# A change to a kernel

A Trainium2 kernel in Tile for eight cores. Each change is traced through the code before it is run; then its result is given, and at the end why.

## The inputs

From the reference program:

~~~python
D_MODEL = 1024
BATCH = 1
SEQ = 512
DEPTH = 2
DN_HEADS = 4
DN_HEAD_DIM = 128
DN_WIDTH = DN_HEADS * DN_HEAD_DIM
DN_CONV = 4
DN_CHUNK = 64
SWA_HEADS = 8
SWA_HEAD_DIM = 64
SWA_WIDTH = SWA_HEADS * SWA_HEAD_DIM
DILATED_CONFIGS = ((128, 1), (512, 4), (2048, 16))
ATTN_BLOCK = 128
ROPE_THETA = 500000.0
ROPE_DIM = SWA_HEAD_DIM // 4
D_MIX = DN_WIDTH + SWA_WIDTH
IN_SPLITS = (3 * DN_WIDTH, DN_WIDTH, DN_HEADS, DN_HEADS, SWA_WIDTH, SWA_WIDTH, SWA_WIDTH)
IN_WIDTH = sum(IN_SPLITS)
D_FF = 2816
FFN_CONV = 3
NORM_EPS = 1e-6
kernel_name = "hymba_style_deltanet_dilated_swa_convglu"
_drawn_inputs = setup_float32
def setup_float32(seed: int = 0) -> dict:
    key = jax.random.key(0)
    ks = jax.random.split(key, 16)
    f32 = jnp.float32
    def normal(k, shape, scale):
        return jax.random.normal(k, shape, f32) * scale
    def gain(k, shape):
        return 1.0 + 0.02 * jax.random.normal(k, shape, f32)
    x = normal(ks[0], (BATCH, SEQ, D_MODEL), 1.0)
    pre_mix_norm = gain(ks[1], (DEPTH, D_MODEL))
    w_in = normal(ks[2], (DEPTH, D_MODEL, IN_WIDTH), D_MODEL ** -0.5)
    dn_conv = normal(ks[3], (DEPTH, DN_CONV, 3 * DN_WIDTH), DN_CONV ** -0.5)
    dn_a_log = jnp.log(jax.random.uniform(ks[4], (DEPTH, DN_HEADS), f32, 1.0, 16.0))
    dt = jnp.exp(jax.random.uniform(ks[5], (DEPTH, DN_HEADS), f32, math.log(1e-3), math.log(1e-1)))
    dn_dt_bias = dt + jnp.log(-jnp.expm1(-dt))
    dn_out_norm = gain(ks[6], (DEPTH, DN_HEAD_DIM))
    w_out = normal(ks[7], (DEPTH, D_MIX, D_MODEL), D_MIX ** -0.5)
    post_mix_norm = gain(ks[8], (DEPTH, D_MODEL))
    pre_ffn_norm = gain(ks[9], (DEPTH, D_MODEL))
    ffn_up = normal(ks[10], (DEPTH, D_MODEL, 2 * D_FF), D_MODEL ** -0.5)
    ffn_conv = normal(ks[11], (DEPTH, FFN_CONV, 2 * D_FF), FFN_CONV ** -0.5)
    ffn_conv_bias = normal(ks[12], (DEPTH, 2 * D_FF), 0.02)
    ffn_down = normal(ks[13], (DEPTH, D_FF, D_MODEL), D_FF ** -0.5)
    post_ffn_norm = gain(ks[14], (DEPTH, D_MODEL))
    return {"x": x, "pre_mix_norm": pre_mix_norm, "w_in": w_in, "dn_conv": dn_conv,
            "dn_a_log": dn_a_log, "dn_dt_bias": dn_dt_bias, "dn_out_norm": dn_out_norm,
            "w_out": w_out, "post_mix_norm": post_mix_norm, "pre_ffn_norm": pre_ffn_norm,
            "ffn_up": ffn_up, "ffn_conv": ffn_conv, "ffn_conv_bias": ffn_conv_bias,
            "ffn_down": ffn_down, "post_ffn_norm": post_ffn_norm}
def setup_float32(seed=0):
    import zlib
    import numpy as np
    out = dict(_drawn_inputs(seed))
    spreads = {}
    factors = {'post_ffn_norm': 3.162}
    for name, (base, spread) in spreads.items():
        noise = np.random.default_rng([zlib.crc32(name.encode()), seed]).standard_normal(out[name].shape)
        drawn = base * np.exp(spread * noise) if base else spread * noise
        out[name] = __import__('jax').numpy.asarray(drawn.astype(out[name].dtype))
    for name, factor in factors.items():
        out[name] = (out[name] * factor).astype(out[name].dtype)
    return out
def setup_inputs():
    return {k: jnp.asarray(v).astype(jnp.bfloat16) for k, v in setup_float32(0).items()}
~~~

## The kernel

This version passes the check below. Parts that the changes do not touch are left out, as marked.

~~~python
import numpy as np
import ml_dtypes
import concourse.bass as bass
from concourse import mybir
BF = mybir.dt.bfloat16
F32 = mybir.dt.float32
ALU = mybir.AluOpType
ACT = mybir.ActivationFunctionType
G8 = [list(range(8))]
EPS = 1e-6
MESH = ("core_a", "core_b", "hbm")
KQ, KK, KV, KZ, KBQ, KBK, KBV, KBA, WC = 0, 128, 256, 384, 512, 576, 640, 704, 712
TW = 259
DFF = 2816
FL = 352
LEVELS = [1, 2, 4, 8, 16, 32, 64]
def input_shard_spec():
    return {"x": (None, MESH, None), "ffn_down": (None, MESH, None)}
def _consts():
    i = np.arange(128)
    ident = np.eye(128)
    levels = []
# ... lines 23 to 33 left out
    pos = np.arange(512, dtype=np.float64)
# ... lines 35 to 47 left out
    mult = ((d >= 0) & (d <= 128)).astype(int) + ((d >= 0) & (d % 4 == 0)) + ((d >= 0) & (d % 16 == 0))
    bias = np.where(mult > 0, 8.0 * np.log(np.maximum(mult, 1)), -240000.0)
# ... lines 50 to 54 left out
def kernel(tc, ins, outs):
# ... lines 56 to 60 left out
    E = mybir.EngineType
# ... lines 62 to 64 left out
    class wk:
        @staticmethod
        def tile(shape, dt, name, tag=None):
            tag = tag or alias.get(name, name)
            return wkp.tile(shape, dt, name=name, tag=tag, bufs=4 if tag in ("ge", "cv") else 2 if tag in two else 1)
    def sm(w, name, dt=F32):
        return smp.tile([128, w], dt, name=name, tag=name, bufs=1)
    def ps(tag, shape, dt=F32, name="ps"):
        return psp.tile(shape, dt, name=name, tag=tag)
    def bc(ap, shape):
        return ap.to_broadcast(shape)
    def dep(inst, on):
        tc.add_manual_dep(inst.ins, on.ins.name, mybir.DependencyInfo(mybir.DependencyClass.Sync, mybir.DependencyReason.DATA), reason="load pacing")
        return inst
    V, T, G = nc.vector, nc.tensor, nc.gpsimd
    class A:
        log = []
    def _logged(f):
        def g(*a, **k):
            r = f(*a, **k)
            if len(a) > 2 and a[2] in (ACT.Exp, ACT.Tanh):
                A.log.append(r.ins.name)
            return r
        return g
    for _n in ("activation", "copy", "preload_act_table_set"):
        setattr(A, _n, staticmethod(_logged(getattr(nc.scalar, _n))))
    A.dma_start = staticmethod(nc.scalar.dma_start)
    def nosync(inst, names):
        for n in names:
            tc.add_manual_dep(inst.ins, n, mybir.DependencyInfo(mybir.DependencyClass.NoSync, mybir.DependencyReason.DATA), reason="table order")
    def manual():
        m = tc.manual_schedule(engines={E.PE, E.Activation, E.DVE, E.SP})
        m.__enter__()
        return m
    def done(m):
        m.__exit__(None, None, None)
    NLE, EXPT, GELU = "natural_log_exp_and_others", "exp_and_others", "gelu_apprx_tanh_and_others"
    if True:
        man = manual()
        A.preload_act_table_set(NLE)
        x_own = cst.tile([64, 1024], BF, name="x_own")
        nc.sync.dma_start(out=x_own[:], in_=ins["x"][0])
        c0d, c1d, c2d, c3d, cfd = (nc.inline_tensor(a, name=n) for a, n in ((c0n, "c0"), (c1n, "c1"), (c2n, "c2"), (c3n, "c3"), (cfn, "cf")))
        c0 = cst.tile(list(c0n.shape), BF, name="c0")
        A.dma_start(out=c0[:], in_=c0d[:, :])
        nrm_n0 = cst.tile([16, 128], BF, name="nrm_n0")
        nrm_n = cst.tile([48, 128], BF, name="nrm_n")
        norms = ("pre_mix_norm", "post_mix_norm", "pre_ffn_norm", "post_ffn_norm")
        A.dma_start(out=nrm_n0[:], in_=ins[norms[0]].rearrange("l (k p) -> (l k) p", p=128))
        on_n = cst.tile([2, 128], BF, name="on_n")
        ab = cst.tile([128, 2, 8], BF, name="ab")
# ... lines 116 to 139 left out
        a_half64 = nc.scalar.snap(a_pid % 2 * 64)
        win = ins["w_in"]
        w_in = [cst.tile([128, 8, WC], BF, name=f"w_in{l}") for l in range(2)]
        def load_win(l, part, on=None):
            w = w_in[l]
            src = win[l].rearrange("(k p) c -> p k c", p=128)
            def seg(off, width, dcol, stride=None):
                if stride:
                    i = nc.sync.dma_start(out=w[:, :, dcol:dcol + 2 * width], in_=src[:, :, bass.ds(off, stride + 1)][:, :, 0:stride + 1:stride])
                else:
                    i = nc.sync.dma_start(out=w[:, :, dcol:dcol + width], in_=src[:, :, bass.ds(off, width)])
                if on is not None:
                    dep(i, on)
# ... lines 153 to 170 left out
        c1 = cst.tile(list(c1n.shape), BF, name="c1")
        c2 = cst.tile(list(c2n.shape), BF, name="c2")
        cf = cst.tile(list(cfn.shape), F32, name="cf")
        cv_n = cst.tile([8, 3, 128], BF, name="cv_n")
        dcv = ins["dn_conv"].rearrange("l j c -> (l j) c")
        def small():
            nc.sync.dma_start(out=cv_n[:], in_=dcv.rearrange("r (j c) -> r j c", c=512)[:, :, bass.ds(h128, 128)])
# ... lines 178 to 183 left out
        cosT, sinT = c2[:, 0:512], c2[:, 512:1024]
        c3 = cst.tile(list(c3n.shape), F32, name="c3")
        w_out = [cst.tile([128, 8, 1024], BF, name=f"w_out{l}") for l in range(2)]
        w_up = [cst.tile([128, 8, 2, FL], BF, name=f"w_up{l}") for l in range(2)]
        w_dn = [cst.tile([128, 3, 1024], BF, name=f"w_dn{l}") for l in range(2)]
        def load_out(l, on):
            dep(nc.sync.dma_start(out=w_out[l][:], in_=ins["w_out"][l].rearrange("(r p) m -> p r m", p=128)), on)
        def load_up(l, on):
            src = ins["ffn_up"][l].rearrange("(k p) c -> p k c", p=128)
            for g in range(2):
                dep(nc.sync.dma_start(out=w_up[l][:, :, g, :], in_=src[:, :, bass.ds(pf352 + g * DFF, FL)]), on)
        def load_dn(l, on):
            dep(nc.sync.dma_start(out=w_dn[l][:, 0:2, :], in_=ins["ffn_down"][l, 0:256, :].rearrange("(k p) m -> p k m", p=128)), on)
            dep(nc.sync.dma_start(out=w_dn[l][0:96, 2, :], in_=ins["ffn_down"][l, 256:352, :]), on)
        def const(val, dt, name, w=128):
            t = cst.tile([128, w], dt, name=name)
            V.memset(t[:], val)
            return t
        ones_d = const(1.0 / 1024, BF, "ones_d")
        ones_1 = const(1.0, BF, "ones_1")
        ones_q = const(128 * EPS, BF, "ones_q")
        ones_h = const(1.0 / 128, BF, "ones_h")
        ones_f = const(1.0, F32, "ones_f")
        KP = [range(0, 1), range(1, 2), range(2, 4), range(4, 6), range(6, 7), range(7, 8)]
        hTs = [cst.tile([128, len(e), 516], BF, name=f"hT{q}") for q, e in enumerate(KP)]
# ... lines 209 to 212 left out
        vtok = cst.tile([128, 4, 128], BF, name="vtok")
# ... lines 214 to 218 left out
        hmask = cst.tile([128, 1], F32, name="hmask")
        V.tensor_copy(hmask[:], half01[:, bass.ds(v_half, 1)])
        epsq = const(128 * EPS * EPS, F32, "epsq", 1)
        halfp = const(0.5, F32, "halfp", 2)
        def param_t(src, rows, width, name):
            p = ps("f", [128, rows], BF, name="pt")
            T.transpose(p[0:width, :], src, ident[0:rows, 0:rows])
            t = cst.tile([128, rows], F32, name=name)
            V.tensor_copy(t[0:width, :], p[0:width, :])
            return t
        def norm_w(n, l):
            if n == 0:
                return nrm0[:, 8 * l:8 * l + 8]
            return nrm[:, 16 * n + 8 * l - 16:16 * n + 8 * l - 8]
        def gather(ho, tag, q):
            ev = hTs[q][:, :, 4:516].rearrange("p k (r t) -> p k r t", r=8)
            with tc.collective(replica_groups=G8, shared_outs=[ev], sems=1, stream=f"ag{tag}{q}") as cc:
                inc = cc.remote_dma_broadcast_einops(ev, ho, remote_sem=cc.sems[0], repeat="R p k t -> S p k R t")
                cc.wait_inc(cc.sems[0], inc, acquire=[ev])
        def warm(n):
            p = ps("g", [128, 512], name="warm")
            for i in range(n):
                T.matmul(p[:], lhsT=ident, rhs=warm_src[:], start=True, stop=True)
        def send(xw, r, tag, nwarm):
            for q, e in enumerate(KP):
                ho = wk.tile([128, len(e), 64], BF, f"ho{q}")
                lasth = V.tensor_tensor(ho[:], xw[:, e.start:e.stop, :], bc(r[:].unsqueeze(1), [128, len(e), 64]), ALU.mult)
                gather(ho[:], tag, q)
            warm(nwarm)
            return lasth
        class Rms:
            def __init__(self):
                self.p = ps("g", [128, 64])
                self.sq = wk.tile([128, 8, 64], BF, "sq")
            def square(self, e, src):
                A.activation(self.sq[:, e, :], src, ACT.Square)
            def add(self, e):
                for k in range(e.start, e.stop):
                    T.matmul(self.p[:], lhsT=ones_d[:], rhs=self.sq[:, k, :], start=(k == 0), stop=(k == 7))
            def rstd(self):
                r = wk.tile([128, 64], F32, "rstd")
                A.activation(r[:], self.p[:], ACT.Ln, bias=eps6[:])
                A.activation(r[:], r[:], ACT.Exp, scale=-0.5)
                return r
        FE = (slice(0, 2), slice(2, 5), slice(5, 8))
        class PostNorm:
            def __init__(self, yps, w, parts):
                self.y, self.w, self.rms = yps, w, Rms()
                self.e = [slice(e.start, e.stop) for e in parts]
                self.yw = wk.tile([128, 8, 64], F32, "yw")
            def piece(self, q):
                e = self.e[q]
                self.rms.square(e, self.y[q][:])
                V.tensor_tensor(self.yw[:, e, :], self.y[q][:], bc(self.w[:, e].unsqueeze(2), [128, e.stop - e.start, 64]), ALU.mult)
            def add(self, q):
                self.rms.add(self.e[q])
            def finish(self, xT, wpre, tag, nwarm):
                r = self.rms.rstd()
                warm(nwarm)
                yr = wk.tile([128, 8, 64], F32, "yw")
                xn = wk.tile([128, 8, 64], F32, "xT") if tag else wk.tile([128, 8, 64], BF, "xb")
# ... lines 280 to 295 left out
                xw = wk.tile([128, 8, 64], F32, "xw")
# ... lines 297 to 304 left out
        xT = wk.tile([128, 8, 64], F32, "xT")
        xw = wk.tile([128, 8, 64], F32, "xw")
# ... lines 307 to 319 left out
        fb_n = cst.tile([16, 384], BF, name="fb_n")
# ... lines 321 to 327 left out
        negea = cst.tile([128, 2], F32, name="negea")
        dtb = cst.tile([128, 2], F32, name="dtb")
# ... lines 330 to 333 left out
        def build_dcd(l, ss=(1, 0, 2)):
            for s in ss:
                d = cst.tile([128, 4, 128], BF, name=f"dcd{l}{s}")
                for j in range(4):
                    V.tensor_scalar(d[:, j, :], ident, cvp[s][:, 4 * l + j:4 * l + j + 1], 0.5, ALU.mult, ALU.mult)
                dcd[l, s] = d
# ... lines 340 to 342 left out
        for l in range(2):
            W = w_in[l]
            def h_(k, lo=0, n=512):
                return hK[k][:, 4 + lo:4 + lo + n]
            def hw_(k):
                return hK[k][:, bass.ds(pe_win, TW)]
            def projb(pp, ks):
                for k in ks:
                    T.matmul(pp[:], lhsT=W[:, k, KBQ:KBQ + 128], rhs=h_(k), start=(k == 0), stop=(k == 7))
            def proj(pp, c, ks):
                for k in ks:
                    i = T.matmul(pp[:], lhsT=W[:, k, c:c + 128], rhs=hw_(k), start=(k == 0), stop=(k == 7))
                return i
            pt = ps("V", [128, 4, 72], name="ptok")
            def projt(ks):
                for k in ks:
                    for t in range(4):
                        T.matmul(pt[:, t, :], lhsT=h_(k, 128 * t, 128), rhs=W[:, k, KBV:KBV + 72],
                                 start=(k == 0 and t == 0), stop=(k == 7), skip_group_check=True)
# ... lines 362 to 376 left out
            def cp(eng, out, src):
                return (A.copy if eng == "A" else V.tensor_copy)(out, src)
            def conv(xp, s, tag):
                pc = ps(tag, [128, 256], name="pc")
                for j in range(4):
                    T.matmul(pc[:], lhsT=dcd[l, s][:, j, :], rhs=xp[:, j:j + 256], start=(j == 0), stop=(j == 3))
                return pc
            def th_(pc):
                th = wk.tile([128, 256], F32, "th")
                A.activation(th[:], pc[:], ACT.Tanh)
                return th
            def silu(th, pc, n):
                a = wk.tile([128, 256], BF, "silu_" + n)
                V.scalar_tensor_tensor(a[:], th[:], 1.0, pc[:], ALU.add, ALU.mult)
                return a
            def xeva(eng, p, n):
                xp = wk.tile([128, TW], BF, "x" + n)
                cp(eng, xp[:], p[:])
                return xp
            def tr(a, tag):
                p = ps(tag, [128, 2, 128], BF, name="ptr")
                for c in range(2):
                    T.transpose(p[:, c, :], a[:, 128 * c:128 * c + 128], ident)
                return p
# ... lines 401 to 415 left out
            am = wk.tile([128, 2, 128], F32, "am")
# ... lines 417 to 425 left out
            for c in range(2):
                T.matmul(pgt[:, c, :], lhsT=am[:, c, :], rhs=triu, start=True, stop=True)
            pkk = ps("g", [128, 2, 128], name="pkk")
            for c in range(2):
                T.matmul(pkk[:, c, :], lhsT=ka[:, 128 * c:128 * c + 128], rhs=ka[:, 128 * c:128 * c + 128], start=True, stop=True)
            bqk = wk.tile([128, 512], BF, "bqk")
            gt = wk.tile([128, 2, 128], BF, "gt")
            A.activation(gt[:], pgt[:], ACT.Exp)
            k2 = wk.tile([128, 256], BF, "k2")
            V.tensor_tensor(k2[:], ka[:], ka[:], ALU.mult)
            V.tensor_scalar(beta[:], beta[:], 0.5, 0.5, ALU.mult, ALU.add)
            pq = ps("f", [128, TW], name="pq") if l else None
            pssq = ps("f", [128, 2], name="pssq")
            for c in range(2):
                T.matmul(pssq[:, c:c + 1], lhsT=k2[:, 128 * c:128 * c + 128], rhs=ones_1[:, 0:1], start=True, stop=True)
# ... lines 441 to 445 left out
            pg = ps("V", [128, 6], name="pg")
            for n, mm_ in enumerate((triu, mgt, ones_f[:])):
                T.matmul(pg[:, 2 * n:2 * n + 2], lhsT=mm_, rhs=g[:], start=True, stop=True)
            eg = sm(6, "eg")
            A.activation(eg[:], pg[:], ACT.Exp)
            eG, eD, dc = eg[:, 0:2], eg[:, 2:4], eg[:, 4:6]
            if l:
                A.copy(bqk[:], pb[:])
            A.copy(vtok[:, :, bass.ds(a_half64, 64)], pt[:, :, 0:64])
            LTu = wk.tile([128, 2, 128], BF, "LTu")
            V.tensor_tensor(LTu[:], pkk[:], gt[:], ALU.mult)
            sse = sm(2, "sse")
            V.tensor_scalar(sse[:], pssq[:], EPS, None, ALU.add)
            Dm = sm(2, "Dm")
            V.reciprocal(Dm[:], sse[:])
            V.tensor_tensor(Dm[:], Dm[:], beta[:], ALU.mult)
            LT = wk.tile([128, 2, 128], BF, "LT")
            G.tensor_tensor(LT[:], LTu[:], bc(Dm[:].unsqueeze(2), [128, 2, 128]), ALU.mult)
            if l == 0:
                projb(pb, range(4, 8))
                A.copy(bqk[:], pb[:])
                pq = ps("f", [128, TW], name="pq")
            proj(pq, KQ, range(4))
            rc = wk.tile([128, 512], BF, "rc")
            gtm = wk.tile([128, 2, 128], BF, "gtm")
# ... lines 471 to 475 left out
            for j in range(len(LEVELS)):
                m = wk.tile([128, 2, 128], BF, f"lm{j}")
# ... lines 478 to 483 left out
                if j == 3 and l == 0:
                    G.tensor_tensor(rc[:], bqk[:], cosT, ALU.mult)
            G.tensor_tensor(rinv[:], sse[:], halfp[:], ALU.pow)
            gtd = wk.tile([128, 2, 128], BF, "gtd")
# ... lines 488 to 491 left out
            def half_x(j):
                for c in range(2):
                    if j == 0:
                        T.matmul(pXU[c][:, 0, :], lhsT=lm[0][:, c, :], rhs=ident, start=False, **mmx)
                        T.matmul(pXU[c][:, 1, :], lhsT=ident, rhs=lm[0][:, c, :], start=False, **mmx)
                    else:
                        T.matmul(pXU[c][:, 0, :], lhsT=U[c][:], rhs=Wv[c][:], start=False, **mmx)
                        if j < 6:
                            T.matmul(pXU[c][:, 1, :], lhsT=Wv[c][:], rhs=U[c][:], start=False, **mmx)
                for c in range(2):
                    X[c] = wk.tile([128, 128], BF, f"X{c}")
                    cp("AV"[c], X[c][:], pXU[c][:, 0])
                for c in range(2):
                    if j < 6:
                        U[c] = wk.tile([128, 128], BF, f"U{c}")
                    A.copy(U[c][:], pXU[c][:, 1])
            def half_w(j):
                for c in range(2):
                    pv = ps("V", [128, 128], name="pv")
                    T.matmul(pv[:], lhsT=lm[j][:, c, :], rhs=X[c][:], start=True, stop=True)
                    Wv[c] = wk.tile([128, 128], BF, f"W{c}")
                    cp("AV"[c], Wv[c][:], pv[:])
            offs = [0, 128, 384, 768]
            pss, Sb, mx, P, den, PT, pPT, pob = {}, {}, {}, {}, {}, {}, {}, {}
            msga = wk.tile([128, 512], BF, "msga")
            def at_s(t):
                n = 128 * (t + 1)
                pss[t] = ps("g", [128, 512], name="pss")
                T.matmul(pss[t][:, 0:n], lhsT=qr[:, 128 * t:128 * t + 128], rhs=kr[:, 0:n], start=True, stop=True)
            def at_m(t):
                n = 128 * (t + 1)
                Sb[t] = wk.tile([128, 512], F32, "Sb")
                mx[t] = sm(1, f"mx{t}")
                V.tensor_tensor_reduce(Sb[t][:, 0:n], pss[t][:, 0:n], c3[:, offs[t]:offs[t] + n], 1.0, -1e30, ALU.add, ALU.max, mx[t][:])
                V.tensor_scalar(mx[t][:], mx[t][:], -0.125, None, ALU.mult)
            def at_e(t):
                n = 128 * (t + 1)
                P[t] = wk.tile([128, n], BF, f"P{t}")
                den[t] = sm(1, f"den{t}")
                A.activation(P[t][:, 0:n], Sb[t][:, 0:n], ACT.Exp, bias=mx[t][:], scale=0.125, accum_out=den[t][:])
            def at_n(t):
                n = 128 * (t + 1)
                V.reciprocal(den[t][:], den[t][:])
                V.tensor_scalar(P[t][:, 0:n], P[t][:, 0:n], den[t][:], None, ALU.mult)
            def at_t(t):
                pPT[t] = ps("g", [128, 512], BF, name="pPT")
                for kb in range(t + 1):
                    T.transpose(pPT[t][:, 128 * kb:128 * kb + 128], P[t][:, 128 * kb:128 * kb + 128], ident)
            def at_c(t, eng="A"):
                n = 128 * (t + 1)
                PT[t] = wk.tile([128, 512], BF, "PT")
                cp(eng, PT[t][:, 0:n], pPT[t][:, 0:n])
            def at_o(t):
                pob[t] = ps("f", [128, 128], name="pob")
                for kb in range(t + 1):
                    T.matmul(pob[t][:], lhsT=vtok[:, kb, :], rhs=PT[t][:, 128 * kb:128 * kb + 128], start=(kb == 0), stop=(kb == t))
            def at_w(t):
                A.copy(msga[:, 128 * t:128 * t + 128], pob[t][:])
            half_x(0)
            prot = ps("g", [128, 512], name="prot")
            T.matmul(prot[:], lhsT=perm, rhs=bqk[:], start=True, stop=True)
            proj(pq, KQ, range(4, 8))
            xq = xeva("A", pq, "q")
            rs = wk.tile([128, 512], BF, "rs")
            V.tensor_tensor(rs[:, 0:256], prot[:, 0:256], sinT[:, 0:256], ALU.mult)
            V.tensor_tensor(DeD[:], Dm[:], eD, ALU.mult)
            V.tensor_scalar(negG[:], eG, -1.0, None, ALU.mult)
            half_w(1)
            pcq = conv(xq, 0, "f")
            V.tensor_tensor(rs[:, 256:512], prot[:, 256:512], sinT[:, 256:512], ALU.mult)
            half_x(1)
            ptk = tr(ka, "g")
            thq = th_(pcq)
            pv_ = ps("f", [128, TW], name="pv_")
            proj(pv_, KV, range(2))
            qr = wk.tile([64, 512], BF, "qr")
            kr = wk.tile([64, 512], BF, "kr")
            V.tensor_tensor(qr[:], rc[0:64, :], rs[0:64, :], ALU.add)
            half_w(2)
            proj(pv_, KV, range(2, 5))
            ktok = wk.tile([128, 2, 128], BF, "ktok")
            A.copy(ktok[:], ptk[:])
            R = wk.tile([128, 2, 256], BF, "R")
            nek = wk.tile([128, 2, 128], BF, "nek")
            G.tensor_tensor(R[:, :, 0:128], ktok[:], bc(DeD[:].unsqueeze(2), [128, 2, 128]), ALU.mult)
            G.tensor_tensor(nek[:], ktok[:], bc(negG[:].unsqueeze(2), [128, 2, 128]), ALU.mult)
            qa = silu(thq, pcq, "q")
            half_x(2)
            proj(pv_, KV, range(5, 8))
            V.tensor_tensor(kr[:], rc[64:128, :], rs[64:128, :], ALU.add)
            q2 = wk.tile([128, 256], BF, "q2")
            G.tensor_tensor(q2[:], qa[:], qa[:], ALU.mult)
            half_w(3)
            at_s(0)
            pqk = ps("f", [128, 2, 128], name="pqk")
            for c in range(2):
                T.matmul(pqk[:, c, :], lhsT=ka[:, 128 * c:128 * c + 128], rhs=qa[:, 128 * c:128 * c + 128], start=True, stop=True)
            xv = xeva("A", pv_, "v")
            at_m(0)
            half_x(3)
            at_s(1)
            pcv = conv(xv, 2, "f")
            at_e(0)
            V.tensor_tensor(R[:, :, 128:256], pqk[:], gtd[:], ALU.mult)
            half_w(4)
            ptq = tr(qa, "f")
            thv = th_(pcv)
            at_m(1)
            half_x(4)
            at_s(2)
            at_e(1)
            va = silu(thv, pcv, "v")
            if l == 0:
# ... lines 605 to 609 left out
                prm = cst.tile([128, 98], F32, name="prm")
# ... lines 611 to 613 left out
                onp = cst.tile([128, 2], F32, name="onp")
                V.tensor_scalar(onp[:], prm[:, 48:50], 0.5, None, ALU.mult)
            half_w(5)
            pz_ = ps("f", [128, TW], name="pz_")
            proj(pz_, KZ, range(3))
            qtok = wk.tile([128, 2, 128], BF, "qtok")
            qt0 = wk.tile([128, 2, 128], BF, "qt0")
            A.copy(qt0[:], ptq[:])
            G.tensor_tensor(qtok[:], qt0[:], bc(eG.unsqueeze(2), [128, 2, 128]), ALU.mult)
            at_n(0)
            half_x(5)
            proj(pz_, KZ, range(3, 5))
            ptv = tr(va, "f")
            at_t(0)
            at_m(2)
            at_c(0)
            half_w(6)
            proj(pz_, KZ, range(5, 8))
            vb = wk.tile([128, 2, 128], BF, "vb")
            V.tensor_tensor(vb[:], ptv[:], bc(rinv[:].unsqueeze(2), [128, 2, 128]), ALU.mult)
            thz = wk.tile([128, 256], F32, "th")
            A.activation(thz[:], pz_[:, 3:TW], ACT.Tanh, scale=0.5)
            at_s(3)
            half_x(6)
            at_e(2)
            at_m(3)
            ZY = wk.tile([128, 2, 256], BF, "ZY")
            for c in range(2):
                pz = ps("V", [128, 256], name="pz")
                T.matmul(pz[:], lhsT=X[c][:], rhs=R[:, c, :], start=True, stop=True)
                cp("AV"[c], ZY[:, c, :], pz[:])
            at_n(1)
            at_o(0)
            at_e(3)
            zs = wk.tile([128, 256], BF, "zs")
            V.scalar_tensor_tensor(zs[:], thz[:], 1.0, pz_[:, 3:TW], ALU.add, ALU.mult)
            pB = ps("V", [128, 128], name="pB")
            T.matmul(pB[:], lhsT=ZY[:, 0, 0:128], rhs=vb[:, 0, :], start=True, stop=True)
            S1 = wk.tile([128, 128], BF, "S1")
            A.copy(S1[:], pB[:])
            paA = ps("X", [128, 256], name="paA")
            T.matmul(paA[:, 128:256], lhsT=qtok[:, 1, :], rhs=ident, start=True, stop=False, skip_group_check=True)
            T.matmul(paA[:], lhsT=nek[:, 1, :], rhs=ZY[:, 1, :], start=False, stop=True, skip_group_check=True)
            at_w(0)
            at_t(1)
            at_c(1)
            AQ1 = wk.tile([128, 256], BF, "AQ1")
            V.tensor_copy(AQ1[:, 0:128], paA[:, 0:128])
            pS = ps("V", [128, 128], name="pS")
            T.matmul(pS[:], lhsT=ZY[:, 1, 0:128], rhs=vb[:, 1, :], start=True, stop=False)
            T.matmul(pS[:], lhsT=AQ1[:, 0:128], rhs=S1[:], start=False, stop=True)
            A.copy(AQ1[:, 128:256], paA[:, 128:256])
            at_n(2)
            S2 = wk.tile([128, 128], BF, "S2")
            V.scalar_tensor_tensor(S2[:], S1[:], dc[:, 1:2], pS[:], ALU.mult, ALU.add)
            stf = cst.tile([128, 8, 128], BF, name=f"stf{l}", tag="stf")
# ... lines 670 to 672 left out
            at_n(3)
            paB = ps("X", [128, 256], name="paB")
            T.matmul(paB[:, 0:128], lhsT=qtok[:, 0, :], rhs=ident, start=True, stop=False, skip_group_check=True)
            T.matmul(paB[:, 0:128], lhsT=nek[:, 0, :], rhs=ZY[:, 0, 128:256], start=False, stop=True, skip_group_check=True)
            T.matmul(paB[:, 128:256], lhsT=ZY[:, 0, 0:128], rhs=nek[:, 0, :], start=False, stop=True, skip_group_check=True)
            at_o(1)
            at_t(2)
            at_w(1)
            at_c(2)
            A.preload_act_table_set(NLE)
            at_t(3)
            M0 = wk.tile([128, 128], BF, "M0")
            V.scalar_tensor_tensor(M0[:], ident, dc[:, 0:1], paB[:, 128:256], ALU.mult, ALU.add)
            Gm = wk.tile([128, 256], BF, "Gm")
            V.tensor_scalar(Gm[:, 0:128], paB[:, 0:128], hmask[:], None, ALU.mult)
            pG = ps("f", [128, 128], name="pG")
            T.matmul(pG[:], lhsT=M0[:], rhs=AQ1[:, 128:256], start=True, stop=True)
            V.tensor_scalar(Gm[:, 128:256], pG[:], hmask[:], None, ALU.mult)
            at_c(3, "V")
            po = ps("V", [128, 256], name="po")
            for c in range(2):
                T.matmul(po[:, 128 * c:128 * c + 128], lhsT=vb[:, c, :], rhs=ZY[:, c, 128:256], start=(c == 0), stop=False, skip_group_check=True)
            T.matmul(po[:, 128:256], lhsT=S1[:], rhs=AQ1[:, 128:256], start=False, stop=False, skip_group_check=True)
            at_o(2)
            T.matmul(po[:], lhsT=stf[:, bass.ds(pe_st, 1), :], rhs=Gm[:], start=False, stop=True, skip_group_check=True)
            o2 = wk.tile([128, 256], BF, "o2")
            og = wk.tile([128, 256], F32, "og")
            ro = wk.tile([128, 256], F32, "ro")
            A.activation(o2[:], po[:], ACT.Square)
            V.scalar_tensor_tensor(og[:], po[:], onp[:, l:l + 1], zs[:], ALU.mult, ALU.mult)
            at_w(2)
            pos = ps("f", [128, 256], name="pos")
            T.matmul(pos[:], lhsT=ones_q[:], rhs=q2[:], start=True, stop=False)
            warm(1)
            at_o(3)
            T.matmul(pos[:], lhsT=ones_h[:], rhs=o2[:], start=False, stop=True)
            at_w(3)
            A.activation(ro[:], pos[:], ACT.Ln, bias=epsq[:])
            A.activation(ro[:], ro[:], ACT.Exp, scale=-0.5)
            def exch(src, name):
                mx_all = cst.tile([128, 8, 64], BF, name=f"{name}{l}", tag=name)
                with tc.collective(replica_groups=G8, shared_outs=[mx_all[:]], sems=1, stream=f"{name}{l}") as cc:
                    inc = cc.remote_dma_broadcast_einops(mx_all[:], src.rearrange("p (s t) -> p s t", s=8), remote_sem=cc.sems[0],
                                                         rearrange="R p S t -> S p R t")
                    cc.wait_inc(cc.sems[0], inc, acquire=[mx_all[:]])
                return mx_all
# ... lines 719 to 722 left out
            mxp = wk.tile([128, 4, 64], BF, "mxp")
# ... lines 724 to 747 left out
            def upm(i, gg, ks):
                if ks[0] == 0:
                    pu[i, gg] = ps("Xf"[gg], [128, 512], name="pu")
                for k in ks:
                    r_ = T.matmul(pu[i, gg][0:fw[i], :], lhsT=w_up[l][:, k, gg, 128 * i:128 * i + fw[i]],
                                  rhs=hK[k][:, 4:516],
                                  start=(k == 0), stop=(k == 7))
                return r_
            cvo, acts = {}, {}
            def tap(i, gg, j):
                return fbp[i][0:fw[i], gg * 6 + l * 3 + j:gg * 6 + l * 3 + j + 1]
            def uconv_a(i, gg):
                w = fw[i]
                cv = wk.tile([128, 512], F32, "cv")
                A.activation(cv[0:w, :], pu[i, gg][0:w, :], ACT.Identity, bias=fbp[i][0:w, 12 + 2 * gg + l:13 + 2 * gg + l], scale=tap(i, gg, 2))
                cvo[i, gg] = cv
            def uconv_v(i, gg):
                w, p, cv = fw[i], pu[i, gg], cvo[i, gg]
                V.scalar_tensor_tensor(cv[0:w, 1:512], p[0:w, 0:511], tap(i, gg, 1), cv[0:w, 1:512], ALU.mult, ALU.add)
                if gg == 0:
                    V.scalar_tensor_tensor(cv[0:w, 2:512], p[0:w, 0:510], tap(i, gg, 0), cv[0:w, 2:512], ALU.mult, ALU.add)
                else:
                    co = wk.tile([128, 512], BF, "ge")
                    V.tensor_copy(co[0:w, 0:2], cv[0:w, 0:2])
                    V.scalar_tensor_tensor(co[0:w, 2:512], p[0:w, 0:510], tap(i, gg, 0), cv[0:w, 2:512], ALU.mult, ALU.add)
                    cvo[i, gg] = co
            def uge(i):
                w = fw[i]
                ge = wk.tile([128, 512], BF, "ge")
                A.activation(ge[0:w, :], cvo[i, 0][0:w, :], ACT.Gelu_apprx_tanh)
                cvo[i, 0] = ge
            def uact(i):
                w = fw[i]
                at = wk.tile([128, 512], BF, f"act{i}")
                V.tensor_tensor(at[0:w, :], cvo[i, 0][0:w, :], cvo[i, 1][0:w, :], ALU.mult)
                acts[i] = at
# ... lines 784 to 812 left out
            def dmm(m, i_s):
                if i_s[0] == 0:
                    pds[m] = ps("gVgVfXgV"[m], [128, 512], name="pd")
                for i in i_s:
                    T.matmul(pds[m][:], lhsT=w_dn[l][0:fw[i], i, 128 * m:128 * m + 128], rhs=acts[i][0:fw[i], :], start=(i == 0), stop=(i == 2))
# ... lines 818 to 821 left out
            MP = [range(0, 2), range(2, 4), range(4, 6), range(6, 7), range(7, 8)]
# ... lines 823 to 825 left out
            for mp, e in enumerate(MP):
                n = len(e)
                ds = wk.tile([128, 8, n, 64], BF, f"dsnd{mp}", tag=("dsnd0", "dsnd1", "dsnd2", "Sb", "Sb")[mp])
# ... lines 829 to 831 left out
                dr = cst.tile([128, 8, 64 * n], BF, name=f"drcv{mp}_{l}", tag=f"drcv{mp}")
# ... lines 833 to 846 left out
        for i, e in enumerate(FE):
# ... lines 848 to 851 left out
            fo = cst.tile([64, w], BF, name=f"fo{i}")
            (V.tensor_copy if i == 2 else A.copy)(fo[:], pf[:])
            fin = cst.tile([64, 8, w], BF, name=f"fin{i}", tag=("w_out0", "w_out1", "w_up0")[i])
# ... lines 855 to 862 left out
~~~

## The check

Each version is built for the chip and then run in the instruction-level simulator with its race detector on. The run must end, and the outputs must be finite and agree with the reference within bounds. A version can fail by a data race, a semaphore race, a deadlock, NaN or inf, wrong values, a read of memory that it has not written, or a refusal by the build. The simulator fills memory that was never written with NaN and refuses most reads of bytes that still belong to an earlier tile. Tile gives a tile its slot at its first write; tiles of one tag take their slots in the order in which the code first writes them, while other ready work may be reordered; a deadlock over slots is found when the kernel is built.

## Change 1, to the kernel above

~~~diff
--- before.py
+++ after.py
@@ -219,6 +219,7 @@
         hmask = cst.tile([128, 1], F32, name="hmask")
         V.tensor_copy(hmask[:], half01[:, bass.ds(v_half, 1)])
         epsq = const(128 * EPS * EPS, F32, "epsq", 1)
+        eps_c = const(EPS / 128, F32, "eps_c", 1)
         halfp = const(0.5, F32, "halfp", 2)
         def param_t(src, rows, width, name):
             p = ps("f", [128, rows], BF, name="pt")
@@ -376,9 +377,10 @@
                 load_dn(1, first)
             def cp(eng, out, src):
                 return (A.copy if eng == "A" else V.tensor_copy)(out, src)
-            def conv(xp, s, tag):
-                pc = ps(tag, [128, 256], name="pc")
-                for j in range(4):
+            def conv(xp, s, tag, js=range(4), pc=None):
+                if pc is None:
+                    pc = ps(tag, [128, 256], name="pc")
+                for j in js:
                     T.matmul(pc[:], lhsT=dcd[l, s][:, j, :], rhs=xp[:, j:j + 256], start=(j == 0), stop=(j == 3))
                 return pc
             def th_(pc):
@@ -425,6 +427,12 @@
             pgt = ps("g", [128, 2, 128], name="pgt")
             for c in range(2):
                 T.matmul(pgt[:, c, :], lhsT=am[:, c, :], rhs=triu, start=True, stop=True)
+            pq = ps("f", [128, TW], name="pq") if l else None
+            pssq = ps("V", [128, 2], name="pssq")
+            for c in range(2):
+                T.matmul(pssq[:, c:c + 1], lhsT=ones_f[:], rhs=eps_c[:], start=(c == 0), stop=False, skip_group_check=True)
+            if l:
+                proj(pq, KQ, range(3))
             pkk = ps("g", [128, 2, 128], name="pkk")
             for c in range(2):
                 T.matmul(pkk[:, c, :], lhsT=ka[:, 128 * c:128 * c + 128], rhs=ka[:, 128 * c:128 * c + 128], start=True, stop=True)
@@ -434,30 +442,28 @@
             k2 = wk.tile([128, 256], BF, "k2")
             V.tensor_tensor(k2[:], ka[:], ka[:], ALU.mult)
             V.tensor_scalar(beta[:], beta[:], 0.5, 0.5, ALU.mult, ALU.add)
-            pq = ps("f", [128, TW], name="pq") if l else None
-            pssq = ps("f", [128, 2], name="pssq")
             for c in range(2):
-                T.matmul(pssq[:, c:c + 1], lhsT=k2[:, 128 * c:128 * c + 128], rhs=ones_1[:, 0:1], start=True, stop=True)
+                T.matmul(pssq[:, c:c + 1], lhsT=k2[:, 128 * c:128 * c + 128], rhs=ones_1[:, 0:1], start=False, stop=True, skip_group_check=True)
             for c in range(2):
                 T.matmul(pXU[c][:, 0, :], lhsT=ident, rhs=ident, start=True, **mmx)
                 T.matmul(pXU[c][:, 1, :], lhsT=ident, rhs=ident, start=False, **mmx)
             if l:
                 projb(pb, [6, 7])
+                proj(pq, KQ, range(3, 8))
             pg = ps("V", [128, 6], name="pg")
             for n, mm_ in enumerate((triu, mgt, ones_f[:])):
                 T.matmul(pg[:, 2 * n:2 * n + 2], lhsT=mm_, rhs=g[:], start=True, stop=True)
             eg = sm(6, "eg")
-            A.activation(eg[:], pg[:], ACT.Exp)
             eG, eD, dc = eg[:, 0:2], eg[:, 2:4], eg[:, 4:6]
+            A.copy(vtok[:, :, bass.ds(a_half64, 64)], pt[:, :, 0:64])
             if l:
                 A.copy(bqk[:], pb[:])
-            A.copy(vtok[:, :, bass.ds(a_half64, 64)], pt[:, :, 0:64])
+                xq = xeva("A", pq, "q")
             LTu = wk.tile([128, 2, 128], BF, "LTu")
             V.tensor_tensor(LTu[:], pkk[:], gt[:], ALU.mult)
             sse = sm(2, "sse")
-            V.tensor_scalar(sse[:], pssq[:], EPS, None, ALU.add)
             Dm = sm(2, "Dm")
-            V.reciprocal(Dm[:], sse[:])
+            V.reciprocal(Dm[:], pssq[:])
             V.tensor_tensor(Dm[:], Dm[:], beta[:], ALU.mult)
             LT = wk.tile([128, 2, 128], BF, "LT")
             G.tensor_tensor(LT[:], LTu[:], bc(Dm[:].unsqueeze(2), [128, 2, 128]), ALU.mult)
@@ -465,7 +471,7 @@
                 projb(pb, range(4, 8))
                 A.copy(bqk[:], pb[:])
                 pq = ps("f", [128, TW], name="pq")
-            proj(pq, KQ, range(4))
+                proj(pq, KQ, range(4))
             rc = wk.tile([128, 512], BF, "rc")
             gtm = wk.tile([128, 2, 128], BF, "gtm")
             rinv = sm(2, "rinv")
@@ -483,6 +489,7 @@
                 lm.append(m)
                 if j == 3 and l == 0:
                     G.tensor_tensor(rc[:], bqk[:], cosT, ALU.mult)
+            V.tensor_copy(sse[:], pssq[:])
             G.tensor_tensor(rinv[:], sse[:], halfp[:], ALU.pow)
             gtd = wk.tile([128, 2, 128], BF, "gtd")
             G.tensor_tensor(gtd[:], gtm[:], bc(Dm[:].unsqueeze(2), [128, 2, 128]), ALU.mult)
@@ -504,7 +511,7 @@
                 for c in range(2):
                     if j < 6:
                         U[c] = wk.tile([128, 128], BF, f"U{c}")
-                    A.copy(U[c][:], pXU[c][:, 1])
+                        A.copy(U[c][:], pXU[c][:, 1])
             def half_w(j):
                 for c in range(2):
                     pv = ps("V", [128, 128], name="pv")
@@ -520,7 +527,7 @@
                 T.matmul(pss[t][:, 0:n], lhsT=qr[:, 128 * t:128 * t + 128], rhs=kr[:, 0:n], start=True, stop=True)
             def at_m(t):
                 n = 128 * (t + 1)
-                Sb[t] = wk.tile([128, 512], F32, "Sb")
+                Sb[t] = wk.tile([128, n], F32, f"Sb{t}")
                 mx[t] = sm(1, f"mx{t}")
                 V.tensor_tensor_reduce(Sb[t][:, 0:n], pss[t][:, 0:n], c3[:, offs[t]:offs[t] + n], 1.0, -1e30, ALU.add, ALU.max, mx[t][:])
                 V.tensor_scalar(mx[t][:], mx[t][:], -0.125, None, ALU.mult)
@@ -542,7 +549,7 @@
                 PT[t] = wk.tile([128, 512], BF, "PT")
                 cp(eng, PT[t][:, 0:n], pPT[t][:, 0:n])
             def at_o(t):
-                pob[t] = ps("f", [128, 128], name="pob")
+                pob[t] = ps("V" if t == 3 else "f", [128, 128], name="pob")
                 for kb in range(t + 1):
                     T.matmul(pob[t][:], lhsT=vtok[:, kb, :], rhs=PT[t][:, 128 * kb:128 * kb + 128], start=(kb == 0), stop=(kb == t))
             def at_w(t):
@@ -550,57 +557,58 @@
             half_x(0)
             prot = ps("g", [128, 512], name="prot")
             T.matmul(prot[:], lhsT=perm, rhs=bqk[:], start=True, stop=True)
-            proj(pq, KQ, range(4, 8))
-            xq = xeva("A", pq, "q")
+            if l == 0:
+                proj(pq, KQ, range(4, 8))
+                xq = xeva("A", pq, "q")
+            A.activation(eg[:], pg[:], ACT.Exp)
+            half_w(1)
+            pcq = conv(xq, 0, "f", range(3))
             rs = wk.tile([128, 512], BF, "rs")
             V.tensor_tensor(rs[:, 0:256], prot[:, 0:256], sinT[:, 0:256], ALU.mult)
+            half_x(1)
+            conv(xq, 0, "f", range(3, 4), pcq)
+            ptk = tr(ka, "g")
+            V.tensor_tensor(rs[:, 256:512], prot[:, 256:512], sinT[:, 256:512], ALU.mult)
+            half_w(2)
+            thq = th_(pcq)
+            pv_ = ps("f", [128, TW], name="pv_")
+            proj(pv_, KV, range(3))
             V.tensor_tensor(DeD[:], Dm[:], eD, ALU.mult)
             V.tensor_scalar(negG[:], eG, -1.0, None, ALU.mult)
-            half_w(1)
-            pcq = conv(xq, 0, "f")
-            V.tensor_tensor(rs[:, 256:512], prot[:, 256:512], sinT[:, 256:512], ALU.mult)
-            half_x(1)
-            ptk = tr(ka, "g")
-            thq = th_(pcq)
-            pv_ = ps("f", [128, TW], name="pv_")
-            proj(pv_, KV, range(2))
-            qr = wk.tile([64, 512], BF, "qr")
-            kr = wk.tile([64, 512], BF, "kr")
-            V.tensor_tensor(qr[:], rc[0:64, :], rs[0:64, :], ALU.add)
-            half_w(2)
-            proj(pv_, KV, range(2, 5))
+            half_x(2)
+            proj(pv_, KV, range(3, 6))
+            qa = silu(thq, pcq, "q")
+            half_w(3)
+            proj(pv_, KV, range(6, 8))
             ktok = wk.tile([128, 2, 128], BF, "ktok")
             A.copy(ktok[:], ptk[:])
             R = wk.tile([128, 2, 256], BF, "R")
             nek = wk.tile([128, 2, 128], BF, "nek")
             G.tensor_tensor(R[:, :, 0:128], ktok[:], bc(DeD[:].unsqueeze(2), [128, 2, 128]), ALU.mult)
             G.tensor_tensor(nek[:], ktok[:], bc(negG[:].unsqueeze(2), [128, 2, 128]), ALU.mult)
-            qa = silu(thq, pcq, "q")
-            half_x(2)
-            proj(pv_, KV, range(5, 8))
-            V.tensor_tensor(kr[:], rc[64:128, :], rs[64:128, :], ALU.add)
-            q2 = wk.tile([128, 256], BF, "q2")
-            G.tensor_tensor(q2[:], qa[:], qa[:], ALU.mult)
-            half_w(3)
-            at_s(0)
             pqk = ps("f", [128, 2, 128], name="pqk")
             for c in range(2):
                 T.matmul(pqk[:, c, :], lhsT=ka[:, 128 * c:128 * c + 128], rhs=qa[:, 128 * c:128 * c + 128], start=True, stop=True)
+            qr = wk.tile([64, 512], BF, "qr")
+            kr = wk.tile([64, 512], BF, "kr")
+            V.tensor_tensor(kr[:], rc[64:128, :], rs[64:128, :], ALU.add)
+            half_x(3)
+            V.tensor_tensor(qr[:], rc[0:64, :], rs[0:64, :], ALU.add)
+            half_w(4)
+            at_s(0)
+            at_s(1)
             xv = xeva("A", pv_, "v")
             at_m(0)
-            half_x(3)
-            at_s(1)
-            pcv = conv(xv, 2, "f")
-            at_e(0)
-            V.tensor_tensor(R[:, :, 128:256], pqk[:], gtd[:], ALU.mult)
-            half_w(4)
+            half_x(4)
+            pcv = conv(xv, 2, "f", range(3))
+            at_m(1)
+            half_w(5)
+            conv(xv, 2, "f", range(3, 4), pcv)
+            at_s(2)
             ptq = tr(qa, "f")
             thv = th_(pcv)
-            at_m(1)
-            half_x(4)
-            at_s(2)
-            at_e(1)
-            va = silu(thv, pcv, "v")
+            V.tensor_tensor(R[:, :, 128:256], pqk[:], gtd[:], ALU.mult)
+            half_x(5)
             if l == 0:
                 pp = ps("f", [128, 98], BF, name="pp")
                 for i in range(3):
@@ -613,40 +621,33 @@
                 nrm = prm[:, 50:98]
                 onp = cst.tile([128, 2], F32, name="onp")
                 V.tensor_scalar(onp[:], prm[:, 48:50], 0.5, None, ALU.mult)
-            half_w(5)
-            pz_ = ps("f", [128, TW], name="pz_")
-            proj(pz_, KZ, range(3))
             qtok = wk.tile([128, 2, 128], BF, "qtok")
             qt0 = wk.tile([128, 2, 128], BF, "qt0")
             A.copy(qt0[:], ptq[:])
             G.tensor_tensor(qtok[:], qt0[:], bc(eG.unsqueeze(2), [128, 2, 128]), ALU.mult)
-            at_n(0)
-            half_x(5)
-            proj(pz_, KZ, range(3, 5))
+            q2 = wk.tile([128, 256], BF, "q2")
+            G.tensor_tensor(q2[:], qa[:], qa[:], ALU.mult)
+            va = silu(thv, pcv, "v")
+            half_w(6)
+            pz_ = ps("f", [128, TW], name="pz_")
+            proj(pz_, KZ, range(2))
             ptv = tr(va, "f")
-            at_t(0)
-            at_m(2)
-            at_c(0)
-            half_w(6)
-            proj(pz_, KZ, range(5, 8))
+            at_e(0)
             vb = wk.tile([128, 2, 128], BF, "vb")
             V.tensor_tensor(vb[:], ptv[:], bc(rinv[:].unsqueeze(2), [128, 2, 128]), ALU.mult)
-            thz = wk.tile([128, 256], F32, "th")
-            A.activation(thz[:], pz_[:, 3:TW], ACT.Tanh, scale=0.5)
+            half_x(6)
+            proj(pz_, KZ, range(2, 4))
             at_s(3)
-            half_x(6)
-            at_e(2)
-            at_m(3)
+            at_e(1)
+            at_m(2)
             ZY = wk.tile([128, 2, 256], BF, "ZY")
             for c in range(2):
                 pz = ps("V", [128, 256], name="pz")
                 T.matmul(pz[:], lhsT=X[c][:], rhs=R[:, c, :], start=True, stop=True)
                 cp("AV"[c], ZY[:, c, :], pz[:])
-            at_n(1)
-            at_o(0)
-            at_e(3)
-            zs = wk.tile([128, 256], BF, "zs")
-            V.scalar_tensor_tensor(zs[:], thz[:], 1.0, pz_[:, 3:TW], ALU.add, ALU.mult)
+            proj(pz_, KZ, range(4, 7))
+            at_e(2)
+            at_n(0)
             pB = ps("V", [128, 128], name="pB")
             T.matmul(pB[:], lhsT=ZY[:, 0, 0:128], rhs=vb[:, 0, :], start=True, stop=True)
             S1 = wk.tile([128, 128], BF, "S1")
@@ -654,60 +655,70 @@
             paA = ps("X", [128, 256], name="paA")
             T.matmul(paA[:, 128:256], lhsT=qtok[:, 1, :], rhs=ident, start=True, stop=False, skip_group_check=True)
             T.matmul(paA[:], lhsT=nek[:, 1, :], rhs=ZY[:, 1, :], start=False, stop=True, skip_group_check=True)
-            at_w(0)
-            at_t(1)
-            at_c(1)
+            proj(pz_, KZ, range(7, 8))
+            at_t(0)
             AQ1 = wk.tile([128, 256], BF, "AQ1")
             V.tensor_copy(AQ1[:, 0:128], paA[:, 0:128])
             pS = ps("V", [128, 128], name="pS")
             T.matmul(pS[:], lhsT=ZY[:, 1, 0:128], rhs=vb[:, 1, :], start=True, stop=False)
             T.matmul(pS[:], lhsT=AQ1[:, 0:128], rhs=S1[:], start=False, stop=True)
+            thz = wk.tile([128, 256], F32, "th")
+            A.activation(thz[:], pz_[:, 3:TW], ACT.Tanh, scale=0.5)
             A.copy(AQ1[:, 128:256], paA[:, 128:256])
-            at_n(2)
+            at_n(1)
             S2 = wk.tile([128, 128], BF, "S2")
             V.scalar_tensor_tensor(S2[:], S1[:], dc[:, 1:2], pS[:], ALU.mult, ALU.add)
             stf = cst.tile([128, 8, 128], BF, name=f"stf{l}", tag="stf")
             with tc.collective(replica_groups=G8, shared_outs=[stf[:]], sems=1, stream=f"stf{l}") as cc:
                 inc = cc.remote_dma_broadcast_einops(stf[:], S2[:], remote_sem=cc.sems[0], repeat="R p f -> S p R f")
                 cc.wait_inc(cc.sems[0], inc, acquire=[stf[:]])
-            at_n(3)
+            at_m(3)
+            at_e(3)
+            at_n(2)
+            zs = wk.tile([128, 256], BF, "zs")
+            V.scalar_tensor_tensor(zs[:], thz[:], 1.0, pz_[:, 3:TW], ALU.add, ALU.mult)
+            A.preload_act_table_set(NLE)
+            at_c(0)
             paB = ps("X", [128, 256], name="paB")
             T.matmul(paB[:, 0:128], lhsT=qtok[:, 0, :], rhs=ident, start=True, stop=False, skip_group_check=True)
             T.matmul(paB[:, 0:128], lhsT=nek[:, 0, :], rhs=ZY[:, 0, 128:256], start=False, stop=True, skip_group_check=True)
             T.matmul(paB[:, 128:256], lhsT=ZY[:, 0, 0:128], rhs=nek[:, 0, :], start=False, stop=True, skip_group_check=True)
-            at_o(1)
+            at_t(1)
+            at_c(1)
             at_t(2)
-            at_w(1)
-            at_c(2)
-            A.preload_act_table_set(NLE)
-            at_t(3)
             M0 = wk.tile([128, 128], BF, "M0")
             V.scalar_tensor_tensor(M0[:], ident, dc[:, 0:1], paB[:, 128:256], ALU.mult, ALU.add)
             Gm = wk.tile([128, 256], BF, "Gm")
             V.tensor_scalar(Gm[:, 0:128], paB[:, 0:128], hmask[:], None, ALU.mult)
             pG = ps("f", [128, 128], name="pG")
             T.matmul(pG[:], lhsT=M0[:], rhs=AQ1[:, 128:256], start=True, stop=True)
+            at_n(3)
             V.tensor_scalar(Gm[:, 128:256], pG[:], hmask[:], None, ALU.mult)
-            at_c(3, "V")
+            at_c(2, "V")
             po = ps("V", [128, 256], name="po")
             for c in range(2):
                 T.matmul(po[:, 128 * c:128 * c + 128], lhsT=vb[:, c, :], rhs=ZY[:, c, 128:256], start=(c == 0), stop=False, skip_group_check=True)
             T.matmul(po[:, 128:256], lhsT=S1[:], rhs=AQ1[:, 128:256], start=False, stop=False, skip_group_check=True)
-            at_o(2)
+            at_o(0)
+            at_w(0)
+            at_t(3)
+            at_c(3, "V")
+            at_o(1)
             T.matmul(po[:], lhsT=stf[:, bass.ds(pe_st, 1), :], rhs=Gm[:], start=False, stop=True, skip_group_check=True)
             o2 = wk.tile([128, 256], BF, "o2")
             og = wk.tile([128, 256], F32, "og")
             ro = wk.tile([128, 256], F32, "ro")
             A.activation(o2[:], po[:], ACT.Square)
             V.scalar_tensor_tensor(og[:], po[:], onp[:, l:l + 1], zs[:], ALU.mult, ALU.mult)
+            at_w(1)
+            at_o(2)
+            at_o(3)
             at_w(2)
             pos = ps("f", [128, 256], name="pos")
             T.matmul(pos[:], lhsT=ones_q[:], rhs=q2[:], start=True, stop=False)
-            warm(1)
-            at_o(3)
             T.matmul(pos[:], lhsT=ones_h[:], rhs=o2[:], start=False, stop=True)
+            A.activation(ro[:], pos[:], ACT.Ln, bias=epsq[:])
             at_w(3)
-            A.activation(ro[:], pos[:], ACT.Ln, bias=epsq[:])
             A.activation(ro[:], ro[:], ACT.Exp, scale=-0.5)
             def exch(src, name):
                 mx_all = cst.tile([128, 8, 64], BF, name=f"{name}{l}", tag=name)
@@ -825,7 +836,7 @@
             drs = []
             for mp, e in enumerate(MP):
                 n = len(e)
-                ds = wk.tile([128, 8, n, 64], BF, f"dsnd{mp}", tag=("dsnd0", "dsnd1", "dsnd2", "Sb", "Sb")[mp])
+                ds = wk.tile([128, 8, n, 64], BF, f"dsnd{mp}", tag=("dsnd0", "dsnd1", "dsnd2", "Sb3", "Sb2")[mp])
                 for m in e:
                     dmm(m, [2] if m < 6 else [0, 1, 2])
                     cp("VA"[m % 2], ds[:, :, m - e.start, :], pds[m][:].rearrange("p (s t) -> p s t", s=8))
~~~

### Trace

1. The hunks in order.
 - `eps_c`: new [128, 1] F32 constant holding EPS/128.
 - `conv`: takes `js` and `pc`, so one PSUM group can be issued in two pieces.
 - Layer 1's `pq` (tag "f") moves up before `pkk`. `pssq` moves from tag "f" to "V" and is seeded by two fp32 matmuls.
 - The k2 matmuls use `start=False`. Layer 1's `xq` moves up, the `vtok` copy precedes the `bqk` copy, and the `eg` Exp moves past `half_x(0)`.
 - `sse` becomes a late copy of `pssq`, and `Dm` takes the reciprocal of `pssq` directly.
 - The last `U` copy goes. `Sb` splits into tags `Sb0`..`Sb3`. `pob[3]` uses "V".
 - The attention and delta-rule sequence is reordered, and `warm(1)` goes.
 - `dsnd3` and `dsnd4` use tags `Sb3` and `Sb2`.

2. The seed. `ones_f` is [128,128] F32 and `eps_c` is [128,1] F32, both in SBUF and both written by `const`. Each product is 128·EPS/128 = EPS per row. At c=0 `start=True` clears the bank's bits over all four quadrants and writes column 0. At c=1 `start=False` finds column 1 clear and overwrites it. The Trainium skill's PSUM page gives exactly this behaviour for a matmul without first_mm. Then k2 at c=0 and c=1 finds set bits and adds. Could another group clear those bits in between? `pq` is in tag "f" and `pkk` in "g", and a PSUM tile is padded to its own bank, so none does. The value is sum+EPS, as before.

3. `sse`. `V.reciprocal(Dm[:], pssq[:])` has one PSUM input, which VectorE may read. `V.tensor_copy(sse[:], pssq[:])` is the line directly before the G pow that reads `sse`, and that pow stays off PSUM. The few unprinted lines between are not guessed at.

4. Tag "V". The bank count per tag is unprinted; four tags appear (X, f, g, V) over eight banks, and two each is taken below. `pt` and `pssq` fill both slots, so `pg` needs `pt` released. Its last printed reader is the `vtok` copy on ACT, written after the `pg` matmuls. Does ACT reach that copy without `pg`? The printed ACT order is gt Exp, vtok copy, bqk copy, and the Exp that reads `pg` is now after `half_x(0)`. The copy needs only `projt`, earlier on PE, so `pg` proceeds. Had `eg` stayed ahead of `vtok` this would be a cycle; the move avoids it.
 `half_w(1)`'s two `pv` tiles need `pssq` (freed by the sse copy, ahead on DVE) and `pg` (freed by the eg Exp, ahead of `half_w(1)` on ACT). In layer 0, bqk's copy needs `projb(4..7)`, after `pg` on PE, and `pg` needs only `vtok`.

5. End of "V". The order is pz, pz, pB, pS, po, pob3. `po` takes the bank freed by S1's copy; `pob[3]` takes the one freed by S2 on DVE. Both readers are earlier on their queues.

6. Tag "f" in order: pq, pcq, pv_, pqk, pcv, ptq, pp (layer 0), pz_, ptv, pG, pob0, pob1, pob2, pos.
 - `pv_` reuses pq after xq.
 - `pqk` reuses pcq after thq and qa, both before `half_w(3)`'s copies.
 - `pcv` reuses pv_ after xv.
 - `ptq` needs pqk freed by the `R` write. That is on DVE after `half_w(5)`'s copy and needs only pqk and gtd, so there is no cycle.

7. `pp` in layer 0: pcv and ptq hold both slots. pcv is freed by `va`, now after `onp` on DVE, and `onp` reads `prm`. So can `pp` get a slot? ptq is freed by `A.copy(qt0[:], ptq[:])`, on ACT after `half_x(5)`. That copy waits for nothing from pp unless the unprinted `prm` copy sits on ACT ahead of it. With the copy on DVE, as `param_t` does, PE waits for qt0 and continues. The copy line is left out, so a cycle cannot be shown; some risk stays here.

8. The rest of "f". pz_ follows qt0 and va, both written before `half_w(6)`. ptv reuses the other bank. pG follows vb. pob0 reuses pz_ after `zs`, which is ahead of `M0` on DVE. pob1 follows Gm's second half, pob2 follows `at_w(0)`, and pos follows `at_w(1)`. Each of those reads runs before its queue could block on the new tile.

9. Tag "g". pss0 and pss1 need prot (second rs, before `half_w(2)`'s DVE copy) and ptk (ktok copy). pss2 needs `at_m(0)`, pss3 `at_m(1)`, pPT0 `at_m(2)`. pPT1 needs `at_m(3)` or `at_c(0)`. pPT2 needs `at_c(0)`, and pPT3 needs `at_c(1)`. `at_m(3)` stands after S2 on DVE, and S2 needs pS, which PE issues before `at_t(1)`.

10. Tag PT. Three copies now precede the first `at_o`. With two buffers, `at_c(2, "V")` stalls DVE until `at_o(0)`. PE reaches `at_o(0)` through pG and po, which need M0 (before the stall) and Gm not at all. `at_c(3, "V")` waits for `at_o(1)`; PE gets there after `at_t(3)`, which needs `at_n(3)`, earlier on DVE, and pPT1 freed by ACT. With one buffer, `at_c(1)` waits for `at_o(0)`, and `at_t(1)` and `at_t(2)` need only `at_c(0)` and `at_m(3)`. `at_c(2)` then waits for `at_o(1)`, and `at_c(3)` for `at_o(2)`, ahead of which the stf matmul needs `Gm` and `stf`. Neither count forms a cycle.

11. Split groups. conv for q runs taps 0..2 then 3; v likewise. `pv_` gets 0–2, 3–5, 6–7. `pz_` gets 0–1, 2–3, 4–6, 7. Layer 1's `pq` gets 0–2, 3–7.

12. Names and tables. `qr` and `kr` are written before `at_s(0)`. `P0` is normalised by `at_n(0)` before `at_t(0)`, and so on for the others. The NLE preload follows at_e(3) and thz; after it ACT has copies, Square, Ln and Exp. The dropped `U` copy at j=6 had no printed consumer, since `half_x(6)` is the last half and reads the j=5 U.

13. `Sb`. Sizes are 512, 1024, 1536 and 2048 bytes, 5120 in all, against 2048 or 4096 before. `dsnd3` and `dsnd4` have 8·1·64·2 = 1024 bytes and fit in Sb3 and Sb2. Growth is at most 3 KiB, and the total cannot be formed from the printed lines.

14. Weighing. No printed line yields a race, wrong value, unwritten read or cycle. The riskiest new access is the `pg` write into `pt`'s bank, closed by the vtok copy standing before the eg Exp. The residual doubt is step 7's unprinted copy, then space. The forecast is a pass.

Verdict before the run: it passes the check (chance of passing: 80 in 100).

### Result

The version passed the check.

## Why change 1 passed

A near version deadlocked:

~~~text
concourse.bass_interp.DeadlockException: Deadlock detected!
Tile pq_1462 (needed by I-1466, InstMatmult from kernel.py::355) is waiting for a slot of tag 'f' of pool 'ps' (bufs=2); all of that tag's slots are held by pb_1379, pssq_1463.
If the tiles on a line above must be live at the same time, raise bufs= for their tag or give some of them another tag.
Core 0, ins I-1467, InstMatmult from kernel.py::355 deadlocked waiting for instruction I-1466, InstMatmult from kernel.py::355 to start in instruction I-1467
Core 0, ins I-1468, InstMatmult from kernel.py::355 deadlocked waiting for instruction I-1467, InstMatmult from kernel.py::355 to start in instruction I-1468
[cut]
~~~

From that version to this one:

~~~diff
--- before.py
+++ after.py
@@ -429,5 +429,5 @@
                 T.matmul(pgt[:, c, :], lhsT=am[:, c, :], rhs=triu, start=True, stop=True)
             pq = ps("f", [128, TW], name="pq") if l else None
-            pssq = ps("f", [128, 2], name="pssq")
+            pssq = ps("V", [128, 2], name="pssq")
             for c in range(2):
                 T.matmul(pssq[:, c:c + 1], lhsT=ones_f[:], rhs=eps_c[:], start=(c == 0), stop=False, skip_group_check=True)
@@ -561,6 +561,6 @@
                 proj(pq, KQ, range(4, 8))
                 xq = xeva("A", pq, "q")
+            A.activation(eg[:], pg[:], ACT.Exp)
             half_w(1)
-            A.activation(eg[:], pg[:], ACT.Exp)
             pcq = conv(xq, 0, "f", range(3))
             rs = wk.tile([128, 512], BF, "rs")
~~~

The place that could most easily break is layer 1's `pq`, now first written by `proj(pq, KQ, range(3))`, ahead of `projb(pb, [6, 7])` and the k2 matmuls on the tensor queue.

The message gives tag 'f' `bufs=2`, held by pb_1379 and pssq_1463. In the near version `pssq = ps("f", [128, 2], name="pssq")`, and its seed matmuls are written just before `proj(pq, KQ, range(3))`. A tile takes its slot at its first write, so pb and pssq filled the tag and pq found none.

Neither holder could leave. pb is released by `A.copy(bqk[:], pb[:])`, which needs `projb(pb, [6, 7])`. pssq is released by its vector reads, which need the k2 matmuls. Both stand behind the blocked `proj` in the manually ordered tensor stream. That is the cycle.

`pssq = ps("V", [128, 2], name="pssq")` moves pssq out, so pq gets the second "f" slot beside pb. In "V", pssq joins `pt`. `pg` then waits for the slot freed by `A.copy(vtok[:, :, bass.ds(a_half64, 64)], pt[:, :, 0:64])`, which now stands ahead of the `eg` Exp on the scalar queue.

The deciding rule, a slot at first write and two slots per tag, comes from the checker and the message.

On a chip. No chip run of this version is shown, and a pass in the simulator leaves that open.

The trace in hindsight. The pass was closed mainly by steps 4 and 6, but the sharpest place was missed.

Step 6 is false in "Tag "f" in order: pq, pcq": in layer 1 pb stands first, still holding a slot when pq is first written. The later pairs hold: pcq takes pb's slot after the bqk copy, and pv_ takes pq's after xq. No step asked whether the early pq finds a slot, which is where the near version failed; pb's allocation line is not printed.

Step 4 is right that `pg` can proceed with the `vtok` copy ahead of the `eg` Exp. Its "pg needs pt released" and "this would be a cycle" are not shown: `pg` could also take pssq's slot once `V.tensor_copy(sse[:], pssq[:])` has read it, no printed line makes that copy wait for `pg`, and no run with the other order is shown.

Steps 4, 7, 10 and 13 rested on left-out lines. The message confirms two slots for "f". The pass settles the doubts over the `prm` copy and over space.

To carry over. When a change writes a PSUM tile earlier, list every tile of that tag still holding a slot at that point, including ones allocated in other lines, and, if they hold all of that tag's slots, check that at least one holder's last reader does not depend on matmuls queued behind the new write.
